# A change to a kernel

A Trainium2 kernel in Tile. Each change is traced through the code before it is run; then its result is given, and at the end why.

## The inputs

From the reference program:

~~~python
D_MODEL = 1024
BATCH = 1
SEQ = 1024
DEPTH = 1
DIFF_HEADS = 4
DIFF_HEAD_DIM = 64
DIFF_VAL_DIM = 2 * DIFF_HEAD_DIM
RET_HEADS = 4
RET_KEY_DIM = 64
RET_VAL_DIM = 128
D_FF = 256 * ((8 * D_MODEL // 3 + 255) // 256)
CONV_WIDTH = 3
Q_BLOCK = 128
RET_CHUNK = 128
NORM_EPS = 1e-6
SUBLN_EPS = 1e-5
SPLIT_SIZES = (
    DIFF_HEADS * DIFF_HEAD_DIM,
    DIFF_HEADS * DIFF_HEAD_DIM,
    DIFF_HEADS * DIFF_HEAD_DIM,
    DIFF_HEADS * DIFF_HEAD_DIM,
    DIFF_HEADS * DIFF_VAL_DIM,
    RET_HEADS * RET_KEY_DIM,
    RET_HEADS * RET_KEY_DIM,
    RET_HEADS * RET_VAL_DIM,
    RET_HEADS * RET_VAL_DIM,
    D_MODEL,
    D_MODEL,
)
D_IN = sum(SPLIT_SIZES)
kernel_name = 'hybrid_diffattn_retention_convffn'
_drawn_inputs = setup_inputs
def setup_inputs(seed: int = 0) -> dict:
    key = jax.random.key(seed)
    ks = jax.random.split(key, 20)
    L, D, F = DEPTH, D_MODEL, D_FF
    nrm = lambda k, shape, fan: jax.random.normal(k, shape, jnp.float32) * (fan ** -0.5)
    gain = lambda k, shape: 1.0 + 0.02 * jax.random.normal(k, shape, jnp.float32)
    return {
        'x': jax.random.normal(ks[0], (BATCH, SEQ, D), jnp.float32),
        'g_mix': gain(ks[1], (L, D)),
        'w_in': nrm(ks[2], (L, D, D_IN), D),
        'lam_q1': 0.1 * jax.random.normal(ks[3], (L, DIFF_HEAD_DIM), jnp.float32),
        'lam_k1': 0.1 * jax.random.normal(ks[4], (L, DIFF_HEAD_DIM), jnp.float32),
        'lam_q2': 0.1 * jax.random.normal(ks[5], (L, DIFF_HEAD_DIM), jnp.float32),
        'lam_k2': 0.1 * jax.random.normal(ks[6], (L, DIFF_HEAD_DIM), jnp.float32),
        'g_diff_sub': gain(ks[7], (L, DIFF_VAL_DIM)),
        'w_diff_proj': nrm(ks[8], (L, DIFF_HEADS * DIFF_VAL_DIM, D), DIFF_HEADS * DIFF_VAL_DIM),
        'w_ret_proj': nrm(ks[9], (L, RET_HEADS * RET_VAL_DIM, D), RET_HEADS * RET_VAL_DIM),
        'w_out': nrm(ks[10], (L, D, D), D),
        'g_ffn': gain(ks[11], (L, D)),
        'w_up': nrm(ks[12], (L, D, 2 * F), D),
        'conv_w': nrm(ks[13], (L, CONV_WIDTH, 2 * F), CONV_WIDTH),
        'conv_b': 0.01 * jax.random.normal(ks[14], (L, 2 * F), jnp.float32),
        'w_down': nrm(ks[15], (L, F, D), F),
        'g_final': gain(ks[16], (D,)),
    }
def setup_inputs(seed=0):
    import zlib
    import numpy as np
    out = dict(_drawn_inputs(seed))
    spreads = {}
    factors = {'lam_q1': 4.679,
     'lam_k1': 3.392,
     'lam_q2': 8.0,
     'g_diff_sub': 6.256,
     'g_ffn': 4.07,
     'conv_b': 8.0,
     'g_final': 2.861}
    for name, (base, spread) in spreads.items():
        noise = np.random.default_rng([zlib.crc32(name.encode()), seed]).standard_normal(out[name].shape)
        drawn = base * np.exp(spread * noise) if base else spread * noise
        out[name] = __import__('jax').numpy.asarray(drawn.astype(out[name].dtype))
    for name, factor in factors.items():
        out[name] = (out[name] * factor).astype(out[name].dtype)
    return out
~~~

## The kernel

This version passes the check below. Parts that the changes do not touch are left out, as marked.

~~~python
# ... lines 1 to 5 stand in the diff
from concourse import mybir
from concourse._compat import with_exitstack
F32 = mybir.dt.float32
F32R = mybir.dt.float32r
AF = mybir.ActivationFunctionType
ALU = mybir.AluOpType
PSUM = bass.MemoryType.PSUM
P = 128
S = 1024
D = 1024
NST = S // P
KB = D // P
NH = 4
HD = 64
DV = 128
DFF = 2816
NF = DFF // P
# ... lines 23 to 30 left out
BUFS = {
    "h0": 8, "h1": 8, "vo": 6, "br": 9, "c": 4, "s": 6, "g": 1, "wraw": 2, "whi": 2, "wlo": 2, "at": 3, "kd": 2, "st": 2,
}
PAR_SUB = 2 * NF * 4
PAR_GAIN = PAR_SUB + 1
PAR_N = PAR_GAIN + 3 * KB
# ... lines 37 to 50 left out
def _unit_columns(w, cols):
    k = w.shape[0] // P
    return w[:, cols].reshape(k, P, len(cols)).transpose(1, 0, 2).reshape(P, k * len(cols))
def _weights(w_in, w_diff, w_ret, w_out, w_up, w_down):
    units = {}
    out = []
    def add(name, block):
# ... lines 58 to 74 left out
    blocks = [np.arange(j * P, (j + 1) * P) for j in range(KB)]
# ... lines 76 to 84 left out
        for q, (row, c) in enumerate(((lo, 0), (hi, 0), (lo, 512), (hi, 512))):
# ... lines 86 to 110 left out
def hybrid_block(ctx: ExitStack, tc: tile.TileContext, units, xT, wall, lams, pars, consts, dist, out):
    nc = tc.nc
    one = ctx.enter_context(tc.tile_pool(name="one", bufs=1))
    tp = ctx.enter_context(tc.tile_pool(name="tp", bufs=2))
    dram = ctx.enter_context(tc.tile_pool(name="dram", bufs=1, space=bass.MemoryType.DRAM))
    small = ctx.enter_context(tc.tile_pool(name="small", bufs=4))
    def t4(tag, name, dt=F32, shape=(P, 1024)):
        return tp.tile(list(shape), dt, tag=tag, name=name, bufs=BUFS[tag])
# ... lines 119 to 126 left out
    eps_n, eps_s = eps[:, 0:1], eps[:, 1:2]
    def gain(i, k):
        at = PAR_GAIN + i * KB + k
        return par[:, at : at + 1]
    def split(src, hi, lo, engine=nc.vector):
        nc.scalar.activation(hi, src, AF.Copy)
        engine.tensor_tensor(lo, src, hi.bitcast(F32), op=ALU.subtract)
    class Queue:
        last = None
        def load(self, out, in_):
            with tc.issue_after(self.last):
                inst = nc.sync.dma_start(out=out, in_=in_)
            self.last = inst.ins
        def load_unit(self, out, name):
            at, width = units[name]
            self.load(out, wall[at : at + P * width].rearrange("(p c) -> p c", p=P))
    queue = Queue()
    table = one.tile([P, 1], F32, name="table")
    def weight(name, tag=None, engine=nc.vector, parts=1):
        n = "_".join(map(str, name))
        at, width = units[name]
        raw = t4("wraw", f"raw_{n}")
        if isinstance(tag, list):
            hi, lo = tag
        elif tag:
            hi, lo = (t4(tag, f"{a}_{n}", F32R) for a in ("hi", "lo"))
        else:
            hi, lo = (t4(f"w{a}", f"{a}_{n}", F32R) for a in ("hi", "lo"))
        block = wall[at : at + P * width].rearrange("(p c) -> p c", p=P)
        for i in range(parts):
            cs = slice(i * width // parts, (i + 1) * width // parts)
            queue.last = nc.sync.dma_start(out=raw[:, cs], in_=block[:, cs]).ins
            split(raw[:, cs], hi[:, cs], lo[:, cs], engine)
        return hi, lo
    def product(ps, terms):
        n = 3 * len(terms)
        i = 0
        for (wh, wl), (ah, al) in terms:
            for w, a in ((wh, ah), (wh, al), (wl, ah)):
                nc.tensor.matmul(ps, w, a, start=i == 0, stop=i == n - 1)
                i += 1
    def channel_major(ps, w, act, n, c):
        cs = slice(c * 512, (c + 1) * 512)
        product(ps, [(tuple(t[:, k * P : (k + 1) * P] for t in w), tuple(t[:, cs] for t in act(k))) for k in range(n)])
    hT = [[t4(f"h{e}", f"hT{e}_{k}", F32R) for k in range(KB)] for e in range(2)]
# ... lines 172 to 179 stand in the diff
                nc.scalar.activation(self.ssum, src, AF.Square)
# ... lines 181 to 189 stand in the diff
                nc.tensor.matmul(
                    tiny[:, i : i + 1], self.ssum[:, i * P : (i + 1) * P], ones[:, 0:1], start=True, stop=True
                )
            nc.scalar.activation(r, tiny[:, :n], AF.Sqrt, bias=eps_n, scale=1.0 / D)
            nc.vector.reciprocal(r, r)
            return r
    def across(r, ps, name):
        n = r.shape[1]
        diag = t4("at", f"diag_{name}", shape=(P, 512))
        for i in range(n):
            nc.vector.tensor_scalar(diag[:, i * P : (i + 1) * P], ident, r[:, i : i + 1], None, op0=ALU.mult)
        nc.tensor.matmul(ps, ones, diag[:, : n * P], start=True, stop=True)
        return ps
    with ExitStack() as first:
        pp = first.enter_context(tc.tile_pool(name="pp", bufs=2, space=PSUM))
# ... lines 205 to 208 left out
        va = [t4("vo", f"va{h}", shape=(P, NST, DV)) for h in range(NH)]
        ssum = t4("g", "ssum")
        first_ps = [psum("gxbr", f"ps_va0_{i}")[:, 0:256] for i in range(NST)]
        squares = [Squares(ssum, slice(c * 512, (c + 1) * 512), f"x{c}") for c in range(2)]
        u = []
        w = None
        for k in range(KB):
            xt = t4("s", f"x{k}")
            tag = "br" if k < 4 else "c" if k < 6 else "vo" if k < 7 else "s"
            hi, lo = (t4(tag, f"u{e}{k}", F32R) for e in range(2))
            for c in range(0, S, 512 if k == 0 else S):
                cs = slice(c, c + (512 if k == 0 else S))
# ... lines 221 to 223 left out
                nc.scalar.activation(hi[:, cs], xt[:, cs], AF.Copy, scale=gain(0, k))
                nc.vector.scalar_tensor_tensor(
                    lo[:, cs], xt[:, cs], gain(0, k), hi[:, cs].bitcast(F32), op0=ALU.mult, op1=ALU.subtract
                )
            u.append((hi, lo))
            for st in range(NST):
                a = [t[:, st * P : (st + 1) * P] for t in u[k]]
                b = [t[:, k % 2 * 256 : (k % 2 + 1) * 256] for t in w]
                for n, (i, j) in enumerate(((0, 0), (0, 1), (1, 0))):
                    nc.tensor.matmul(first_ps[st], a[i], b[j], start=k + n == 0, stop=k == KB - 1 and n == 2)
            for sq in squares:
                sq.add(xt[:, sq.cs])
            if k == 3:
                nc.sync.dma_start(out=cst, in_=consts)
        def to_va(st, p, ps):
            for h in range(2 * p, 2 * p + 2):
                nc.scalar.activation(va[h][:, st, :], ps[:, h % 2 * DV : (h % 2 + 1) * DV], AF.Copy)
# ... lines 241 to 243 left out
        rows = [across(rst_x[c], psum("r", f"row_x{c}"), f"x{c}") for c in range(2)]
# ... lines 245 to 300 left out
        def gemm(name, tags, nm, done, engine=nc.vector):
# ... lines 302 to 329 left out
        def attention(h, qs, ks):
            oa.append(t4("vo", f"oa{h}", shape=(P, NST, DV)))
            for i in (3, 7, 6, 5, 4, 2, 1, 0):
                width = (i + 1) * P
                row = small.tile([P, 9], F32, tag="row", name=f"row{h}_{i}")
                z, rz, mn, ratio = row[:, 0:2], row[:, 2:4], row[:, 4:8], row[:, 8:9]
                ss = []
                for m in range(2):
                    s = t4("s", f"s{h}_{i}_{m}")
                    low_ = 3e38
                    for c in range(0, width, 512):
# ... lines 341 to 347 left out
                        at = mn[:, 2 * m + (c > 0) : 2 * m + (c > 0) + 1]
# ... lines 349 to 361 left out
                for k0 in range(0, i + 1, 4):
# ... lines 363 to 366 left out
                    at = t4("at", f"at{h}_{i}_{k0}", shape=(P, 512))
# ... lines 368 to 390 left out
        def retention_gate(h):
            t = t4("br" if h < 2 else "s", f"sgr{h}")
            def silu(cs, ps):
                nc.scalar.activation(t[:, cs], ps, AF.Sigmoid)
                nc.vector.tensor_tensor(t[:, cs], t[:, cs], ps, op=ALU.mult)
# ... lines 396 to 409 left out
        def branch(o, ssq, of, nm, tags, finish):
# ... lines 411 to 417 left out
            for h in range(NH):
                hi, lo = (t4(tags[h], f"{nm}{e}{h}", F32R) for e in range(2))
# ... lines 420 to 440 left out
        for c in range(NST):
# ... lines 442 to 472 left out
            kd = t4("kd", f"kd{c}", shape=(P, 256))
            nc.vector.tensor_tensor(
                kd.rearrange("p (h d) -> p h d", h=NH), pk.rearrange("p (h d) -> p h d", h=NH),
                kd_c.broadcast_to([P, NH, HD]), op=ALU.mult,
            )
            pu = psum("r", f"pu{c}")
            for p in range(2):
                vs = slice(p * 256, (p + 1) * 256)
                nc.tensor.matmul(pu[:, vs], kd[:, p * P : (p + 1) * P], v[:, vs], start=True, stop=True)
            new = t4("st", f"state{c}", shape=(P, 2, DV))
            for h, p, rows, hs in heads:
                if c:
                    nc.vector.scalar_tensor_tensor(
                        new[rows, p, :], state[rows, p, :], math.exp(float(LOG_G[h]) * P), pu[rows, hs], op0=ALU.mult, op1=ALU.add
                    )
                else:
                    nc.vector.tensor_copy(new[rows, p, :], pu[rows, hs])
# ... lines 490 to 492 left out
        def gated(j, names, b, g):
            gemm((names[0], j), "gx", f"{names[0]}{j}", lambda cs, ps: nc.scalar.activation(g[:, cs], ps, AF.Sigmoid))
            w = weight((names[1], j))
            for c in range(2):
                cs = slice(c * 512, (c + 1) * 512)
                ps = psum("gx", f"ps{names[1]}{j}_{c}")
                channel_major(ps, w, lambda k: b[k], NH, c)
                nc.vector.tensor_tensor(g[:, cs], g[:, cs], ps, op=ALU.mult)
        merged = [t4("br" if j < 5 else "s" if j < 7 else "vo", f"merged{j}") for j in range(KB)]
        for j in range(KB):
            gated(j, ("ga", "pa"), aT, merged[j])
        def finish_r(h, pt, hi, lo, cs):
            y = t4("at", f"y{h}_{cs.start}", shape=(P, 512))
            nc.vector.tensor_tensor(y, pt, sgr[h][:, cs], op=ALU.mult)
            split(y, hi, lo)
        rT = branch(orr, ssq_r, lambda h, st: orr[st // 2][:, st % 2 * NH + h, :], "r", ("c", "c", "br", "br"), finish_r)
        HK = KB // 2
        t12 = []
        for j in (0, 4, 1, 5, 2, 6, 3, 7):
            g = t4("s", f"gr{j}")
            gated(j, ("gt", "pr"), rT, g)
            nc.vector.tensor_tensor(merged[j], merged[j], g, op=ALU.add)
            if j >= HK:
                b11, b12, b22 = merged[j - HK][:, 0:512], merged[j - HK][:, 512:], merged[j][:, 512:]
                t12.append(t4("vo", f"t12_{j - HK}"))
                t1, t2 = t12[-1][:, 0:512], t12[-1][:, 512:]
                nc.vector.tensor_tensor(t1, b12, b11, op=ALU.subtract)
                nc.vector.tensor_tensor(t2, b22, t1, op=ALU.subtract)
                nc.gpsimd.tensor_tensor(b12, b22, b12, op=ALU.subtract)
    pq = ctx.enter_context(tc.tile_pool(name="pq", bufs=4, space=PSUM, reuse_waits="tile"))
# ... lines 523 to 532 stand in the diff
        for (w, at), a in zip(ws, acts):
            for x, y in ((0, 0), (0, 512), (512, 0)):
                nc.tensor.matmul(
                    ps[:, cols], w[:, x + at : x + at + P], a[:, y + cols.start : y + cols.stop],
# ... lines 537 to 550 stand in the diff
            self.tiles = ({}, {})
            self.s24 = {}
        def load(self, k, q):
            tiles = self.tiles[q % 2]
            if q < 2:
                tiles[k] = t4(self.tags[q][k], f"{self.name}{'uv'[q]}{k}")
# ... lines 557 to 638 stand in the diff
    }
    def into(x, squares, complete=None):
        def evict(p, d, ps, cols):
# ... lines 642 to 648 stand in the diff
                        sq.add(y[:, sq.cs])
# ... lines 650 to 684 stand in the diff
        for k in range(HK):
            wo.load(k, q)
    for d in range(KB):
# ... lines 688 to 861 stand in the diff
    wall = np.concatenate([b.ravel() for b in blocks])
    lams = np.concatenate([a[n].reshape(HD) for n in ("lam_q1", "lam_k1", "lam_q2", "lam_k2")])
    lams = np.ascontiguousarray(np.broadcast_to(lams[None], (P, 4 * HD)))
    taps = np.concatenate([a["conv_w"][0], a["conv_b"]], axis=0)
    taps = taps.reshape(4, 2, NF, P).transpose(3, 1, 2, 0).reshape(P, 8 * NF)
    gains = np.stack([g.reshape(KB, P) for g in (a["g_mix"], a["g_ffn"], a["g_final"])])
    gains = gains.transpose(2, 0, 1).reshape(P, 3 * KB)
    pars = np.ascontiguousarray(np.concatenate([taps, a["g_diff_sub"].reshape(P, 1), gains], axis=1))
    consts, dist = _constants()
    arrays = {
        "x": np.ascontiguousarray(a["x"].reshape(S, D).T), "wall": wall, "lams": lams, "pars": pars,
        "consts": consts, "dist": dist,
    }
    return units, arrays
def build(units, arrays):
    import concourse.bacc as bacc
    nc = bacc.Bacc("TRN2", target_bir_lowering=False, num_devices=1)
    args = [nc.dram_tensor(f"in_{n}", a.shape, mybir.dt.from_np(a.dtype), kind="ExternalInput").ap() for n, a in arrays.items()]
    out = nc.dram_tensor("out_0", (D, S), F32, kind="ExternalOutput").ap()
    with tile.TileContext(nc, schedule_with_timeline_sim=True) as tc:
        hybrid_block(tc, units, *args, out)
    return nc
def kernel(**inputs):
    from concourse.bass_utils import run_bass_kernel_spmd
# ... lines 886 to 888 left out
    return np.ascontiguousarray(r.results[0]["out_0"].T).reshape(1, S, D)
~~~

## The check

Each version is built for the chip and then run in the instruction-level simulator with its race detector on. The run must end, and the outputs must be finite and agree with the reference within bounds. A version can fail by a data race, a semaphore race, a deadlock, NaN or inf, wrong values, a read of memory that it has not written, or a refusal by the build. The simulator fills memory that was never written with NaN and refuses most reads of bytes that still belong to an earlier tile. Tile gives a tile its slot at its first write; tiles of one tag take their slots in the order in which the code first writes them, while other ready work may be reordered; a deadlock over slots is found when the kernel is built.

## Change 1, to the kernel above

~~~diff
--- before.py
+++ after.py
@@ -1,5 +1,6 @@
 import math
 from contextlib import ExitStack
+from functools import partial
 import numpy as np
 import concourse.bass as bass
 import concourse.tile as tile
@@ -172,8 +173,13 @@
     def of_h(k):
         return [t[k] for t in hT]
     class Squares:
-        def __init__(self, ssum, cs, name, engine=nc.gpsimd, last=1):
-            self.ssum, self.n, self.cs, self.name, self.engine, self.last = ssum[:, cs], 0, cs, name, engine, last
+        def __init__(self, ssum, cs, name, defer=False):
+            self.ssum, self.n, self.cs, self.name, self.defer = ssum[:, cs], 0, cs, name, defer
+            self.waiting = []
+        def flush(self):
+            for sq, engine in self.waiting:
+                engine.tensor_tensor(self.ssum, self.ssum, sq, op=ALU.add)
+            self.waiting = []
         def add(self, src):
             self.n += 1
             if self.n == 1:
@@ -181,9 +187,12 @@
                 return
             sq = t4("at", f"sq_{self.name}_{self.n}", shape=(P, self.cs.stop - self.cs.start))
             nc.scalar.activation(sq, src, AF.Square)
-            engine = nc.vector if self.n > KB - self.last else self.engine
-            engine.tensor_tensor(self.ssum, self.ssum, sq, op=ALU.add)
+            self.flush()
+            self.waiting.append((sq, nc.vector if self.defer or self.n == KB else nc.gpsimd))
+            if not self.defer:
+                self.flush()
         def rstd(self, tiny):
+            self.flush()
             n = (self.cs.stop - self.cs.start) // P
             r = small.tile([P, 4], F32, tag="rst", name=f"rst_{self.name}", bufs=2)[:, :n]
             for i in range(n):
@@ -523,10 +532,6 @@
     first_half, second_half = slice(0, 512), slice(512, S)
     def bank(tag, name):
         return pq.tile([P, 512], F32, tag=tag, name=name)
-    def form(tag, src, name, engine=nc.vector):
-        t = t4(tag, name, F32R)
-        split(src, t[:, 0:512], t[:, 512:], engine)
-        return t
     def part(ps, ws, acts, start, stop, cols=slice(0, 512)):
         n = 3 * len(ws)
         i = 0
@@ -537,14 +542,48 @@
                     start=start and i == 0, stop=stop and i == n - 1, skip_group_check=True,
                 )
                 i += 1
-    def sub(out, a, b, engine=nc.gpsimd):
+    def sub(out, a, b, engine=nc.vector):
         engine.tensor_tensor(out, a, b, op=ALU.subtract)
-    def plus(out, a, b, engine=nc.gpsimd):
+    def plus(out, a, b, engine=nc.vector):
         engine.tensor_tensor(out, a, b, op=ALU.add)
+    def copy(out, a):
+        nc.scalar.activation(out, a, AF.Copy)
+    class Form:
+        def __init__(self, tag, src, name):
+            self.tag, self.src, self.name = tag, src, name
+        def hi(self):
+            self.t = t4(self.tag, self.name, F32R)
+            self.x = self.src()
+            copy(self.t[:, 0:512], self.x)
+        def lo(self, engine=nc.vector):
+            sub(self.t[:, 512:], self.x, self.t[:, 0:512].bitcast(F32), engine)
     n_forms = [0]
-    def weight_form(src, name, engine=nc.vector):
+    def weight_form(src, name):
         n_forms[0] += 1
-        return form(("whi", "wlo")[n_forms[0] % 2], src, name, engine)
+        return Form(("whi", "wlo")[n_forms[0] % 2], src, name)
+    class Step:
+        def __init__(self, label, mm, load=(), sums=(), forms=(), pre=(), post=()):
+            self.label, self.mm, self.load, self.sums, self.forms = label, mm, list(load), list(sums), list(forms)
+            self.pre, self.post = list(pre), list(post)
+    LOAD, SUMS, HI, LO = 9, 4, 3, 2
+    steps, index = [], {}
+    def step(label, *args, **kwargs):
+        index[label] = len(steps)
+        steps.append(Step(label, *args, **kwargs))
+    def spread(first, last, ops):
+        i, j = (index[x] if isinstance(x, tuple) else x for x in (first, last))
+        for n, op in enumerate(ops):
+            steps[i + n * (j + 1 - i) // len(ops)].post.append(op)
+    def issue():
+        n = len(steps)
+        for i in range(-LOAD, n):
+            for ahead, ops in (
+                (LOAD, lambda s: s.load), (SUMS, lambda s: s.sums), (HI, lambda s: [f.hi for f in s.forms]),
+                (LO, lambda s: [f.lo for f in s.forms]), (0, lambda s: s.pre + [s.mm] + s.post),
+            ):
+                if 0 <= i + ahead < n:
+                    for op in ops(steps[i + ahead]):
+                        op()
     class Resident:
         def __init__(self, name, first, second, sums):
             self.name, self.tags, self.sums = name, (first, second), sums
@@ -557,82 +596,84 @@
             queue.load_unit(tiles[k][:, q // 2 * 512 : q // 2 * 512 + 512], (self.name, k, q))
         def sum2(self, k):
             u, v = (t[k] for t in self.tiles)
+            sub(u[:, 0:512], u[:, 0:512], u[:, 512:])
             if k % 2 == 0:
                 self.pair = t4(self.sums, f"{self.name}s2_{k}")
             self.s24[k] = self.pair[:, k % 2 * 512 : k % 2 * 512 + 512]
-            sub(self.s24[k], v[:, 512:], u[:, 0:512], nc.vector)
-            return self.s24[k]
+            sub(self.s24[k], v[:, 512:], u[:, 0:512])
+        def sum1(self, k):
+            u, v = (t[k] for t in self.tiles)
+            plus(u[:, 512:], u[:, 512:], v[:, 512:])
     class Loaded(Resident):
-        def __call__(self, p, k):
+        def loads(self, p, k):
+            return []
+        def prepare(self, p, k):
+            if p == 6:
+                self.sum2(k)
+            if p == 5:
+                self.sum1(k)
+            if p == 3:
+                sub(self.s24[k], self.tiles[1][k][:, 0:512], self.s24[k])
+        def side(self, p, k):
+            u, v = (t[k] for t in self.tiles)
+            s = self.s24.get(k)
+            return {1: u[:, 0:512], 7: u[:, 0:512], 2: v[:, 0:512], 4: v[:, 512:], 6: s, 3: s, 5: u[:, 512:]}[p]
+    class Streamed(Resident):
+        def loads(self, p, k):
+            return [partial(self.load, k, q) for q in {1: (0,), 2: (1, 2), 6: (3,)}.get(p, ())]
+        def prepare(self, p, k):
+            if p in (1, 2):
+                return
             u, v = (t[k] for t in self.tiles)
             if p == 6:
-                sub(u[:, 0:512], u[:, 0:512], u[:, 512:], nc.vector)
-                return self.sum2(k)
+                self.sum2(k)
             if p == 5:
-                plus(u[:, 512:], u[:, 512:], v[:, 512:], nc.vector)
-                return u[:, 512:]
+                self.sum1(k)
+            if p == 7:
+                sub(v[:, 0:512], v[:, 0:512], v[:, 512:])
             if p == 3:
-                sub(self.s24[k], v[:, 0:512], self.s24[k], nc.vector)
-                return self.s24[k]
-            return {1: u[:, 0:512], 7: u[:, 0:512], 2: v[:, 0:512], 4: v[:, 512:]}[p]
-    class Streamed(Resident):
-        def __call__(self, p, k):
-            if p == 1:
-                self.load(k, 0)
-                return self.tiles[0][k][:, 0:512]
-            if p == 2:
-                self.load(k, 1)
-                self.load(k, 2)
-                return self.tiles[1][k][:, 0:512]
-            u, v = (t[k] for t in self.tiles)
-            if p == 6:
-                self.load(k, 3)
-                sub(u[:, 0:512], u[:, 0:512], u[:, 512:], nc.vector)
-                return self.sum2(k)
-            if p == 5:
-                plus(u[:, 512:], u[:, 512:], v[:, 512:], nc.vector)
-                return u[:, 512:]
-            if p == 7:
-                sub(v[:, 0:512], v[:, 0:512], v[:, 512:], nc.vector)
-            if p == 3:
-                plus(v[:, 0:512], v[:, 0:512], u[:, 0:512], nc.vector)
-            return {7: u[:, 0:512], 3: v[:, 0:512], 4: v[:, 512:]}[p]
-    def seven_parts(name, order, n, weights, acts, tag, evict, tails=(), before=(), loads=()):
-        a = b = None
+                plus(v[:, 0:512], v[:, 0:512], u[:, 0:512])
+        def side(self, p, k):
+            u = self.tiles[0][k]
+            if p in (1, 7, 5):
+                return u[:, 512:] if p == 5 else u[:, 0:512]
+            return self.s24[k] if p == 6 else self.tiles[1][k][:, 512:] if p == 4 else self.tiles[1][k][:, 0:512]
+    def seven_parts(name, order, n, weights, act_loads, act_sums, act_side, tag, evict, tails):
+        banks = {}
+        def matmuls(p, forms, k, ds, cols, last):
+            if k == 0:
+                for d in range(4):
+                    if p in (1, 2, 5):
+                        banks["a" if p == 1 else "b", d] = bank("a" if p == 1 else "b", f"{name}{p}_{d}")
+            for d in ds:
+                ps = banks["a" if p in (1, 6, 7, 4) else "b", d]
+                part(ps, [(w.t, d * P) for w, _ in forms], [a.t for _, a in forms], p in (1, 2, 5) and k == 0, last, cols)
+        def out(p, d, cols):
+            evict(p, d, banks["a" if p in (1, 6, 7, 4) else "b", d], cols)
         for p in order:
-            if p in before:
-                before[p]()
-            if p == 1:
-                a = [bank("a", f"{name}_a{d}") for d in range(4)]
-            if p in (2, 5):
-                b = [bank("b", f"{name}_b{p}_{d}") for d in range(4)]
-            ps = a if p in (1, 6, 7, 4) else b
-            n_last, columns = tails[p] if p in tails else (0, [slice(0, 512)])
-            ws, las = [], []
+            n_last, columns = tails[p] if p in tails else (0, ())
+            late = []
             for k in range(n):
-                w = weight_form(weights(p, k), f"w{name}{p}_{k}")
-                act = form(tag(p, k), acts(p, k), f"a{name}{p}_{k}")
+                forms = (
+                    weight_form(partial(weights.side, p, k), f"w{name}{p}_{k}"),
+                    Form(tag(p, k), partial(act_side, p, k), f"a{name}{p}_{k}"),
+                )
+                load = weights.loads(p, k) + act_loads(p, k)
+                sums = [partial(weights.prepare, p, k), *act_sums(p, k)]
                 if k < n - n_last:
-                    for d in range(4):
-                        part(ps[d], [(w, d * P)], [act], p in (1, 2, 5) and k == 0, k == n - 1)
+                    post = [partial(out, p, d, slice(0, 512)) for d in range(4)] if k == n - 1 else []
+                    mm = partial(matmuls, p, [forms], k, range(4), slice(0, 512), k == n - 1)
+                    step((name, p, k), mm, load, sums, forms, post=post)
                 else:
-                    ws.append(w)
-                    las.append(act)
-            if p in loads:
-                loads[p]()
-            for cols in columns:
+                    late.append((forms, load, sums))
+            for c, cols in enumerate(columns):
                 for d in range(4):
-                    if ws:
-                        part(ps[d], [(w, d * P) for w in ws], las, False, True, cols)
-                    evict(p, d, ps[d], cols)
-    x2, x2_saved = [], []
-    def merged_side(p, k):
-        b11, b12 = (merged[k][:, c] for c in (first_half, second_half))
-        b21, b22 = (merged[k + HK][:, c] for c in (first_half, second_half))
-        t1, t2 = t12[k][:, 0:512], t12[k][:, 512:]
-        if p == 5:
-            sub(t2, b21, t2)
-        return {1: b11, 2: b21, 6: t2, 5: t1, 7: b12, 3: b22, 4: t2}[p]
+                    mine = late if c + d == 0 else []
+                    mm = partial(matmuls, p, [f for f, _, _ in late], n - 1, [d], cols, True)
+                    step(
+                        (name, p, "d", c, d), mm, [x for _, y, _ in mine for x in y], [x for _, _, y in mine for x in y],
+                        [x for y, _, _ in mine for x in y], post=[partial(out, p, d, cols)],
+                    )
     TARGET = {
         1: (0, first_half, 0), 2: (0, first_half, 1), 6: (0, second_half, 0), 5: (4, second_half, 0),
         7: (4, second_half, 1), 3: (0, second_half, 1), 4: (4, first_half, 1),
@@ -642,7 +683,7 @@
             block, cs, done = TARGET[p]
             y = x[block + d]
             cs = slice(cs.start + cols.start, cs.start + cols.stop)
-            plus(y[:, cs], y[:, cs], ps[:, cols], nc.vector)
+            plus(y[:, cs], y[:, cs], ps[:, cols])
             if done:
                 for sq in squares:
                     if sq.cs.start < cs.stop and cs.start < sq.cs.stop:
@@ -650,35 +691,23 @@
                 if complete:
                     complete(block + d, cs)
         return evict
+    class Norm:
+        def __init__(self, sq):
+            self.sq, self.n = sq, sq.cs.stop - sq.cs.start
+        def start(self):
+            self.sq.flush()
+        def column(self):
+            self.ps = bank("b", f"row_{self.sq.name}")[:, : self.n]
+            self.r = self.sq.rstd(self.ps[:, 0:4])
+        def across(self):
+            across(self.r, self.ps, self.sq.name)
+            self.row = t4("at", f"rowsb_{self.sq.name}", shape=(P, self.n))
+            copy(self.row, self.ps)
+    x2, x2_saved = [], []
     n1, n2 = second_half, first_half
-    SIDES = {1: "h1", 2: "br", 5: "br", 6: "h0", 7: "h0", 3: "c", 4: "h1"}
-    sides = {}
-    def side(p, k, src):
-        sides[p, k] = form("br" if (p, k) == (3, HK - 1) else SIDES[p], src, f"f{p}_{k}")
-    def normalize_x2(k, cs, row):
-        nc.vector.scalar_tensor_tensor(x2[k][:, cs], x2[k][:, cs], gain(1, k), row, op0=ALU.mult, op1=ALU.mult)
-    def norm_row(sq):
-        r = sq.rstd(bank("b", f"tiny_{sq.name}"))
-        return across(r, bank("b", f"row_{sq.name}")[:, : sq.cs.stop - sq.cs.start], sq.name)
     ssum = t4("vo", "ssum2")
-    squares = [Squares(ssum, cs, f"f{i}", nc.vector) for i, cs in enumerate((first_half, second_half))]
-    AHEAD = 3
-    def raw_up(name, f, tag, note=""):
-        t = t4(tag, f"raw_{name}{f}{note}")
-        queue.load_unit(t, (name, f))
-        return t
-    rows, first_raw = {}, []
-    def before_part_2():
-        for f in range(AHEAD):
-            first_raw.append(raw_up("zg", f, ("wraw", "wraw", "h0")[f], "e"))
-        rows[1] = norm_row(squares[1])
-        for k in range(HK):
-            normalize_x2(k, n1, rows[1])
-            side(1, k, x2[k][:, n1])
-    def before_part_4():
-        for k in range(HK):
-            normalize_x2(HK + k, n1, rows[1])
-            side(2, k, x2[HK + k][:, n1])
+    squares = [Squares(ssum, cs, f"f{i}", defer=True) for i, cs in enumerate((first_half, second_half))]
+    norm1, norm2 = Norm(squares[1]), Norm(squares[0])
     tc.keep_in_program_order(nc.scalar.activation(table, eps_n, AF.Sqrt))
     wo = Loaded("wo", ["g", "wraw", "wraw", "h0"], ["h0"] * HK, "h0")
     for q in (0, 2, 1, 3):
@@ -688,174 +717,267 @@
         x2.append(t4("h1" if d < HK else "s", f"x2_{d}"))
         x2_saved.append(dram.tile([P, S], F32, name=f"x2_saved{d}"))
         queue.load(x2[d], xT[d * P : (d + 1) * P, :])
+    def merged_side(p, k):
+        b11, b12 = (merged[k][:, c] for c in (first_half, second_half))
+        b21, b22 = (merged[k + HK][:, c] for c in (first_half, second_half))
+        t1, t2 = t12[k][:, 0:512], t12[k][:, 512:]
+        return {1: b11, 2: b21, 6: t2, 5: t1, 7: b12, 3: b22, 4: t2}[p]
+    def merged_sum4(k):
+        t2 = t12[k][:, 512:]
+        sub(t2, merged[k + HK][:, first_half], t2, nc.gpsimd)
     seven_parts(
-        "wo", (1, 6, 5, 7, 3, 2, 4), HK, wo, merged_side, lambda p, k: "h0" if p == 1 and k < 2 else "c",
+        "wo", (1, 6, 5, 7, 3, 4, 2), HK, wo, lambda p, k: [],
+        lambda p, k: [partial(merged_sum4, k)] if p == 7 else [], merged_side,
+        lambda p, k: "h0" if p == 1 and k < 2 else "c",
         into(x2, squares, lambda d, cs: nc.sync.dma_start(out=x2_saved[d][:, cs], in_=x2[d][:, cs])),
-        tails={p: (2, [slice(0, 512)]) for p in (3, 2, 4)}, before={2: before_part_2, 4: before_part_4},
+        {p: (2, [slice(0, 512)]) for p in (3, 4, 2)},
     )
+    SIDES = {1: "h1", 2: "br", 5: "br", 6: "h0", 7: "h0", 3: "c", 4: "h1"}
+    sides = {
+        (p, k): Form("br" if (p, k) == (3, HK - 1) else SIDES[p], None, f"f{p}_{k}") for p in SIDES for k in range(HK)
+    }
+    def b(i, j, k):
+        return x2[k + (HK if i == 2 else 0)][:, n1 if j == 1 else n2]
+    def side_ops(p, k, src):
+        def hi():
+            sides[p, k].src = src
+            sides[p, k].hi()
+        return [hi, lambda: sides[p, k].lo()]
+    def normalized(i, j, k):
+        def go():
+            y, row = b(i, j, k), (norm1 if j == 1 else norm2).row
+            at = k + (HK if i == 2 else 0)
+            nc.vector.scalar_tensor_tensor(y, y, gain(1, at), row, op0=ALU.mult, op1=ALU.mult)
+        return go
+    t1 = {}
+    def sum_t1(k):
+        if k % 2 == 0:
+            t1[k] = t4("s", f"t1_{k}")
+            t1[k], t1[k + 1] = t1[k][:, 0:512], t1[k][:, 512:]
+        sub(t1[k], b(1, 2, k), b(1, 1, k))
+    def raw_up(raws, name, f, tag, note=""):
+        raws[f] = t4(tag, f"raw_{name}{f}{note}")
+        queue.load_unit(raws[f], (name, f))
+    EARLY, AHEAD = 4, 3
     cw = par[:, 0 : 8 * NF].rearrange("p (s f c) -> p s f c", s=2, c=4)
-    def up_part(ps, p, w, start, stop):
-        part(ps, [(w, k * P) for k in range(HK)], [sides[p, k] for k in range(HK)], start, stop)
-    def up_first(f, raw, engine=nc.vector):
-        a = bank("a", f"up_a{f}")
-        z = t4("vo", f"zg_{f}")
-        up_part(a, 1, weight_form(raw[:, 0:512], f"wf1_{f}", engine), True, True)
-        nc.scalar.activation(z[:, n1], a, AF.Copy)
-        return a, z
-    def up_second(f, raw, z, engine=nc.vector):
-        b = bank("b", f"up_b{f}")
-        up_part(b, 2, weight_form(raw[:, 512:], f"wf2_{f}", engine), True, True)
-        plus(z[:, n1], z[:, n1], b, nc.vector)
-    def up_fifth(f, s1):
-        b = bank("b", f"up_c{f}")
-        up_part(b, 5, weight_form(s1, f"wf5_{f}"), True, True)
-        return b
-    def up_rest(f, raw_g, raw_u, a, zg, b=None, before=lambda p: None):
-        a11, a12, a21, a22 = raw_g[:, 0:512], raw_g[:, 512:], raw_u[:, 0:512], raw_u[:, 512:]
-        engine = nc.gpsimd if b else nc.vector
-        sub(a11, a11, a21, engine)
-        s2 = t4("at", f"s2_{f}", shape=(P, 512))
-        sub(s2, a22, a11, engine)
-        plus(a21, a21, a22, engine)
-        sub(a12, a12, s2, engine)
-        s1, s3, s4 = a21, a11, a12
-        before(6)
-        up_part(a, 6, weight_form(s2, f"wf6_{f}"), False, True)
-        nc.scalar.activation(zg[:, n2], a, AF.Copy)
-        if b is None:
-            b = up_fifth(f, s1)
-        zu = t4("vo", f"zu_{f}")
-        nc.scalar.activation(zu[:, n2], b, AF.Copy)
-        before(7)
-        up_part(a, 7, weight_form(s3, f"wf7_{f}"), False, True)
-        plus(zu[:, n2], zu[:, n2], a, nc.vector)
-        before(3)
-        up_part(b, 3, weight_form(s4, f"wf3_{f}"), False, True)
-        plus(zg[:, n2], zg[:, n2], b, nc.vector)
-        before(4)
-        up_part(a, 4, weight_form(a22, f"wf4_{f}"), False, True)
-        nc.scalar.activation(zu[:, n1], a, AF.Copy)
-        return zg, zu
-    def conv(z, side, f):
-        y = t4("s", f"y{side}_{f}")
-        t = cw[:, side, f, :]
-        nc.scalar.activation(y, z, AF.Identity, bias=t[:, 3:4], scale=t[:, 2:3])
-        nc.vector.scalar_tensor_tensor(y[:, 2:], z[:, : S - 2], t[:, 0:1], y[:, 2:], op0=ALU.mult, op1=ALU.add)
-        nc.vector.scalar_tensor_tensor(y[:, 1:], z[:, : S - 1], t[:, 1:2], y[:, 1:], op0=ALU.mult, op1=ALU.add)
-        return y
+    raw_e, raw_s, raw_g, raw_u = {}, {}, {}, {}
+    bank_a, bank_b, bank_c, zg, zu, s2, u3 = ({} for _ in range(7))
+    def up_matmuls(ps, p, w, start):
+        part(ps, [(w.t, k * P) for k in range(HK)], [sides[p, k].t for k in range(HK)], start, True)
+    def up_step(f, p, src, banks, start, load=(), sums=(), post=()):
+        w = weight_form(src, f"wf{p}_{f}")
+        tag = "a" if banks is bank_a else "b"
+        def mm():
+            if start:
+                banks[f] = bank(tag, f"up{p}_{f}")
+            up_matmuls(banks[f], p, w, start)
+        step(("up", f, p), mm, load, sums, [w], post=post)
+    def up_first(f, early):
+        def z1():
+            zg[f] = t4("vo", f"zg_{f}")
+            copy(zg[f][:, n1], bank_a[f])
+        tag = ("wraw", "wraw", "h0", "h0")[f] if early else "s"
+        up_step(f, 1, lambda: raw_e[f][:, 0:512], bank_a, True, [partial(raw_up, raw_e, "zg", f, tag, "e")], post=[z1])
+    def up_second(f):
+        up_step(
+            f, 2, lambda: raw_e[f][:, 512:], bank_b, True, post=[lambda: plus(zg[f][:, n1], zg[f][:, n1], bank_b[f])]
+        )
+    def up_fifth(f, raws, early):
+        a21, a22 = (lambda: raws[f][:, 0:512]), (lambda: raws[f][:, 512:])
+        def zu2():
+            zu[f] = t4("vo", f"zu_{f}")
+            copy(zu[f][:, n2], bank_c[f])
+        up_step(
+            f, 5, a21, bank_c, True, [partial(raw_up, raws, "zu", f, "c", "e")] if early else (),
+            [lambda: plus(a21(), a21(), a22())], [] if early else [zu2],
+        )
+        return zu2
+    def up_rest(f):
+        a11, a12, a21, a22 = (
+            (lambda raws=raws, cs=cs: raws[f][:, cs])
+            for raws, cs in ((raw_g, first_half), (raw_g, second_half), (raw_u, first_half), (raw_u, second_half))
+        )
+        def sums6():
+            sub(a11(), a11(), a21())
+            s2[f] = t4("at", f"s2_{f}", shape=(P, 512))
+            sub(s2[f], a22(), a11())
+        def u2():
+            copy(zg[f][:, n2], bank_a[f])
+        def zu2_u3():
+            if f < EARLY:
+                zu2()
+            u3[f] = t4("at", f"u3_{f}", shape=(P, 512))
+            copy(u3[f], bank_a[f])
+        tags = ("wraw", "wraw") if f % 2 == 0 else ("g", "c")
+        load = [partial(raw_up, raws, n, f, t) for raws, n, t in zip((raw_g, raw_u), ("zg", "zu"), tags)]
+        up_step(f, 6, lambda: s2[f], bank_a, False, load, [sums6], [u2])
+        if f >= EARLY:
+            zu2 = up_fifth(f, raw_u, False)
+        else:
+            zu2 = fifth[f]
+        up_step(f, 7, a11, bank_a, False, post=[zu2_u3])
+        up_step(
+            f, 3, lambda: s2[f], bank_c, False, sums=[lambda: sub(s2[f], a12(), s2[f])],
+            post=[
+                lambda: plus(zu[f][:, n2], zu[f][:, n2], u3[f]),
+                lambda: plus(zg[f][:, n2], zg[f][:, n2], bank_c[f]),
+            ],
+        )
+        up_step(f, 4, a22, bank_a, False, post=[lambda: copy(zu[f][:, n1], bank_a[f])])
+    for f in range(EARLY):
+        up_first(f, True)
+    for f in range(EARLY):
+        up_second(f)
+    fifth = [up_fifth(f, raw_s, True) for f in range(EARLY)]
+    for f in range(NF):
+        up_rest(f)
+        if EARLY <= f + AHEAD < NF:
+            up_first(f + AHEAD, False)
+            up_second(f + AHEAD)
     FK = NF // 2
-    saved = {}
+    saved, y_of = {}, {}
     def save(p, k, src):
         saved[p, k] = dram.tile([P, 512], F32, name=f"act{p}_{k}")
         nc.sync.dma_start(out=saved[p, k], in_=src)
-    even = [None]
-    def gate(f, z):
-        yg, yu = (conv(z[i], i, f) for i in range(2))
-        nc.scalar.activation(yg, yg, AF.Silu)
-        nc.vector.tensor_tensor(yg, yg, yu, op=ALU.mult)
-        k = f // 2
-        if f % 2 == 0:
-            even[0] = yg
-            save(1, k, yg[:, first_half])
-            return
-        b11, b12 = even[0][:, first_half], even[0][:, second_half]
-        b21, b22 = yg[:, first_half], yg[:, second_half]
-        save(2, k, b21)
-        save(3, k, b22)
-        ta, tb = t4("s", f"ta{k}"), t4("s", f"tb{k}")
-        t1, t2, t3, t4n = ta[:, 0:512], ta[:, 512:], tb[:, 0:512], tb[:, 512:]
-        sub(t1, b12, b11)
-        sub(t2, b22, t1)
-        sub(t3, b22, b12)
-        sub(t4n, b21, t2)
-        for p, t in ((5, t1), (6, t2), (7, t3), (4, t4n)):
-            save(p, k, t)
-    rows[0] = norm_row(squares[0])
-    started = {f: up_first(f, first_raw[f]) for f in range(AHEAD)}
-    up_second(0, first_raw[0], started[0][1])
-    t1 = []
-    for k in range(HK):
-        normalize_x2(k, n2, rows[0])
-        t1.append(t4("at", f"t1_{k}", shape=(P, 512)))
-        sub(t1[k], x2[k][:, n2], x2[k][:, n1], nc.vector)
-        side(5, k, t1[k])
-        if k < AHEAD - 1:
-            up_second(k + 1, first_raw[k + 1], started[k + 1][1])
-        normalize_x2(HK + k, n2, rows[0])
-        b11, b12, b22 = x2[k][:, n1], x2[k][:, n2], x2[HK + k][:, n2]
-        sub(b11, b22, t1[k], nc.vector)
-        sub(b12, b22, b12)
-    fifth = {}
-    for f in range(AHEAD):
-        raw = raw_up("zu", f, "c", "e")
-        plus(raw[:, 0:512], raw[:, 0:512], raw[:, 512:], nc.vector)
-        fifth[f] = up_fifth(f, raw[:, 0:512])
-    def other_sides(p):
-        for k in range(HK):
-            if p == 6:
-                side(6, k, x2[k][:, n1])
-            if p == 7:
-                side(7, k, x2[k][:, n2])
-            if p == 3:
-                side(3, k, x2[HK + k][:, n2])
-            if p == 4:
-                t4k = x2[HK + k][:, n1]
-                sub(t4k, t4k, x2[k][:, n1])
-                side(4, k, t4k)
-    z = {}
-    for f in range(NF):
-        raw_g, raw_u = raw_up("zg", f, "wraw"), raw_up("zu", f, "wraw")
-        def before(p):
-            if f == 0:
-                other_sides(p)
-            elif p == 7:
-                gate(f - 1, z.pop(f - 1))
-        z[f] = up_rest(f, raw_g, raw_u, *started.pop(f), fifth.pop(f, None), before)
-        g = f + AHEAD
-        if g < NF:
-            raw = raw_up("zg", g, ("g", "c")[f % 2], "e")
-            started[g] = up_first(g, raw)
-            up_second(g, raw, started[g][1])
-    gate(NF - 1, z.pop(NF - 1))
-    tc.keep_in_program_order(nc.scalar.activation(table, eps_n, AF.Sqrt))
+    def gate_ops(f):
+        y = {}
+        def conv(side, j):
+            z = (zg, zu)[side][f]
+            t = cw[:, side, f, :]
+            if j == 2:
+                y[side] = t4("s", f"y{side}_{f}")
+                nc.scalar.activation(y[side], z, AF.Identity, bias=t[:, 3:4], scale=t[:, 2:3])
+                return
+            n = 2 - j
+            nc.vector.scalar_tensor_tensor(
+                y[side][:, n:], z[:, : S - n], t[:, j : j + 1], y[side][:, n:], op0=ALU.mult, op1=ALU.add
+            )
+        def silu():
+            nc.scalar.activation(y[0], y[0], AF.Silu)
+            if f == NF - 1:
+                nc.scalar.activation(table, eps_n, AF.Sqrt)
+        def gated_block():
+            nc.vector.tensor_tensor(y[0], y[0], y[1], op=ALU.mult)
+            y_of[f] = y[0]
+            k = f // 2
+            if f % 2 == 0:
+                save(1, k, y[0][:, first_half])
+            else:
+                save(2, k, y[0][:, first_half])
+                save(3, k, y[0][:, second_half])
+        def sums(j):
+            k = f // 2
+            even, odd = y_of[f - 1], y_of[f]
+            b11, b12, b21, b22 = even[:, first_half], even[:, second_half], odd[:, first_half], odd[:, second_half]
+            if j == 0:
+                y["t"] = t4("s", f"t12g_{k}")
+            ta, tb = y["t"][:, 0:512], y["t"][:, 512:]
+            out, p, q, r = ((ta, b12, b11, 5), (tb, b22, ta, 6), (b12, b22, b12, 7), (b11, b21, tb, 4))[j]
+            sub(out, p, q, nc.gpsimd)
+            save(r, k, out)
+        ops = [
+            [partial(conv, 0, 2)], [partial(conv, 0, 0), partial(conv, 1, 2)], [partial(conv, 0, 1), silu],
+            [partial(conv, 1, 0)], [partial(conv, 1, 1)], [gated_block], [],
+        ]
+        if f % 2:
+            ops[6] = [partial(sums, 0), partial(sums, 1)]
+            ops.append([partial(sums, 2), partial(sums, 3)])
+        return ops
     x3 = []
-    def load_x3(blocks):
-        def go():
-            for d in blocks:
-                x3.append(t4("vo" if d < 6 else "s", f"x3_{d}"))
-                queue.load(x3[d], x2_saved[d])
-        return go
-    n_acts = [0]
-    def gated_side(p, k):
-        tag = ("wraw", "g", "wraw", "c")[n_acts[0] % 4]
-        n_acts[0] += 1
-        t = t4(tag, f"act{p}_{k}_in")[:, 0:512]
-        queue.load(t, saved[p, k])
-        return t
-    ssum = t4("s", "ssum3")
+    def load_x3(d):
+        x3.append(t4("vo" if d < 6 else "s", f"x3_{d}"))
+        queue.load(x3[d], x2_saved[d])
+    gated = {}
+    def load_gated(p, k):
+        gated[p, k] = t4(("wraw", "g", "wraw", "c")[len(gated) % 4], f"act{p}_{k}_in")[:, 0:512]
+        queue.load(gated[p, k], saved[p, k])
     columns = [slice(0, 256), slice(256, 512)]
-    squares = [Squares(ssum, cs, f"y{i}", nc.vector) for i, cs in enumerate((*columns, second_half))]
-    def finish(i):
-        cs = squares[i].cs
-        n = cs.stop - cs.start
-        row = norm_row(squares[i])
-        row_sb = t4("at", f"row_y{i}", shape=(P, n))
-        nc.scalar.activation(row_sb, row, AF.Copy)
-        for d in (4, 0, 5, 1, 6, 2, 7, 3):
-            y = x3[d][:, cs]
+    ssum_y = []
+    up = [["h1"] * 4 + ["br"] * 4 + ["h0"] * 3, ["h0"] + ["br"] * 4 + ["h0"] * 4 + ["br", "h1"]]
+    wd = Streamed("wd", *up, "h1")
+    squares_y = []
+    seven_parts(
+        "wd", (1, 2, 6, 5, 7, 3, 4), FK, wd, lambda p, k: [partial(load_gated, p, k)], lambda p, k: [],
+        lambda p, k: gated[p, k], lambda p, k: "c", into(x3, squares_y), {4: (3, columns)},
+    )
+    def begin_y():
+        ssum = t4("s", "ssum3")
+        squares_y.extend(Squares(ssum, cs, f"y{i}", defer=True) for i, cs in enumerate((*columns, second_half)))
+    norm_y = {}
+    def finish_ops(i):
+        def column():
+            norm_y[i] = Norm(squares_y[i])
+            norm_y[i].start()
+            norm_y[i].column()
+        def scaled(d):
+            cs = squares_y[i].cs
+            y, row = x3[d][:, cs], norm_y[i].row
             if d < 3:
                 nc.scalar.activation(y, y, AF.Copy, scale=gain(2, d))
-                nc.gpsimd.tensor_tensor(y, y, row_sb, op=ALU.mult)
+                nc.gpsimd.tensor_tensor(y, y, row, op=ALU.mult)
             else:
                 nc.vector.scalar_tensor_tensor(y, y, gain(2, d), row, op0=ALU.mult, op1=ALU.mult)
             nc.sync.dma_start(out=out[d * P : (d + 1) * P, cs], in_=y)
-    up = [["h1"] * 4 + ["br"] * 4 + ["h0"] * 3, ["h0"] + ["br"] * 4 + ["h0"] * 4 + ["br", "h1"]]
-    seven_parts(
-        "wd", (1, 2, 6, 5, 7, 3, 4), FK, Streamed("wd", *up, "h1"), gated_side, lambda p, k: "c", into(x3, squares), tails={4: (3, columns)},
-        before={4: lambda: finish(2)}, loads={1: load_x3(range(4)), 5: load_x3(range(4, KB))},
+        return column, lambda: norm_y[i].across(), [partial(scaled, d) for d in (4, 0, 5, 1, 6, 2, 7, 3)]
+    def at(label, *ops):
+        steps[index[label]].post.extend(ops)
+    def ahead_of(label, *ops):
+        steps[index[label]].pre.extend(ops)
+    at(("wo", 4, 0), norm1.start)
+    ahead_of(("wo", 4, "d", 0, 0), norm1.column)
+    ahead_of(("wo", 4, "d", 0, 2), norm1.across)
+    spread(
+        ("wo", 4, "d", 0, 2), ("wo", 2, "d", 0, 3),
+        [x for k in range(HK) for x in (normalized(1, 1, k), *side_ops(1, k, partial(b, 1, 1, k)))],
     )
-    finish(0)
-    finish(1)
+    spread(
+        ("wo", 2, "d", 0, 1), ("up", 2, 1),
+        [x for k in range(HK) for x in (normalized(2, 1, k), *side_ops(2, k, partial(b, 2, 1, k)))],
+    )
+    at(("wo", 2, "d", 0, 3), norm2.start)
+    ahead_of(("up", 1, 1), norm2.column)
+    ahead_of(("up", 2, 1), norm2.across)
+    spread(
+        ("up", 2, 1), ("up", 2, 2),
+        [
+            x for k in range(HK)
+            for x in (normalized(1, 2, k), partial(sum_t1, k), *side_ops(5, k, lambda k=k: t1[k]))
+        ],
+    )
+    spread(
+        ("up", 2, 2), ("up", 2, 5),
+        [
+            x for k in range(HK)
+            for x in (
+                normalized(2, 2, k), lambda k=k: sub(b(1, 1, k), b(2, 2, k), t1[k]),
+                lambda k=k: sub(b(1, 2, k), b(2, 2, k), b(1, 2, k), nc.gpsimd),
+                lambda k=k: sub(b(2, 1, k), b(2, 1, k), b(1, 1, k), nc.gpsimd),
+                *side_ops(6, k, partial(b, 1, 1, k)),
+            )
+        ],
+    )
+    for p, first, last, src in (
+        (7, ("up", 1, 5), ("up", 3, 5), (1, 2)), (3, ("up", 3, 5), ("up", 0, 6), (2, 2)),
+        (4, ("up", 0, 6), ("up", 0, 7), (2, 1)),
+    ):
+        spread(first, last, [x for k in range(HK) for x in side_ops(p, k, partial(b, *src, k))])
+    for f in range(NF):
+        for j, ops in enumerate(gate_ops(f)):
+            steps[index["up", f, 4] + j + 1].post.extend(ops)
+    steps[index["wd", 2, 0]].load = [partial(load_x3, d) for d in range(4)] + steps[index["wd", 2, 0]].load
+    steps[index["wd", 5, 0]].load = [partial(load_x3, d) for d in range(4, KB)] + steps[index["wd", 5, 0]].load
+    at(("wd", 1, FK - 1), begin_y)
+    column, row, rest = finish_ops(2)
+    ahead_of(("wd", 4, 1), column)
+    ahead_of(("wd", 4, 2), row)
+    spread(("wd", 4, 2), ("wd", 4, 7), rest)
+    column, row, rest = finish_ops(0)
+    ahead_of(("wd", 4, "d", 1, 2), column)
+    at(("wd", 4, "d", 1, 3), row, *rest)
+    column, row, rest = finish_ops(1)
+    at(("wd", 4, "d", 1, 3), column, row, *rest)
+    with tc.manual_schedule(engines={getattr(mybir.EngineType, n) for n in ("PE", "DVE", "Activation", "Pool")}):
+        issue()
 def arrange(inputs):
     a = {k: np.asarray(v) for k, v in inputs.items()}
     units, blocks = _weights(a["w_in"][0], a["w_diff_proj"][0], a["w_ret_proj"][0], a["w_out"][0], a["w_up"][0], a["w_down"][0])
~~~

### Trace

1. The diff in order:
   - `Squares` gains `defer` and `waiting`, with `sq` in tag "at" (3 slots).
   - `form` is replaced by `Form.hi` (ScalarE copy) and `Form.lo` (VectorE subtract).
   - `Step`, `spread` and `issue` arrive, with leads LOAD 9, SUMS 4, HI 3, LO 2.
   - `sum2`, `sum1`, `prepare` and `side` are split for `Loaded` and `Streamed`.
   - `seven_parts` emits steps. Its banks are "a" and "b", 4 each.
   - `Norm` copies its row into "at".
   - The wo order becomes 1,6,5,7,3,4,2, and `merged_sum4` moves.
   - The x2 sides, `up_step`, `up_rest` and the gate ops are rebuilt. EARLY is 4, and s2 and u3 use "at".
   - wd and the final norms are rebuilt, and everything is issued under `manual_schedule`.

2. Step numbers. For wo, p=1 is 0-3, 6 is 4-7, 5 is 8-11 and 7 is 12-15. Part 3 is 16,17 plus tails 18-21, part 4 is 22,23 plus 24-27, and part 2 is 28,29 plus 30-33. For up, p=1 of f=0..3 is 34-37, p=2 is 38-41 and p=5 is 42-45. Then `up_rest(0)` is 46 (p6), 47 (p7), 48 (p3), 49 (p4), and `up_rest(1)` is 50-53. Next come 54 and 55 for f=4 parts 1 and 2, and `up_rest(2)` is 56-59.

3. wo in-place sums. Does `sum2` overwrite `u[:, 0:512]` before form 1 has read it? `sum2(k)` is emitted at i=k, and the part 1 `lo` at i=k-2. `sum1` for k=0 is emitted at 4, after `sum2` at 0. The p=3 rewrite of `s24` is emitted at 12,13,14, while p=6's last `lo` is at 5. `merged_sum4` rewrites t2 at 8-11, also after 5. All are closed by these positions.

4. Weight form slots, whi and wlo with 2 each. At i=15 both late forms of step 18 are allocated while forms 15, 16 and 17 live, which is five tiles on four slots. ScalarE then waits for PE's step 15. That matmul needs only its `lo`, emitted at i=13, so no cycle forms. At i=21 the form of step 24 waits for matmul 21, whose operands are likewise already emitted.

5. Tag "at" around the norms. `sq_f0_2` is taken at 25, and diag and row of norm1 before 26. `sq_f0_3` at 26 waits for diag, freed by the `ones` matmul emitted ahead of it. Later adds hold the row, one waiting sq and one new sq, which is 3. Norm2 at 36 takes diag and the new row, after the old row's last reader at 35, so at most 3 again. No cycle appears.

6. PSUM. Norm1 takes a "b" bank at 24, after part 3's evictions, and the row copy at 26 frees it before part 2 takes four at 28. `bank_c` for f=0..3 fills "b" from 42 to 45. f=4 asks for one at 55, after f=0's part 3 at 48. `bank_a` for f=4 at 54 follows f=0's part 4 at 49. Closed.

7. h0, h1, c and vo.
   - h1: side 4 reuses x2[0..3], last read by side 7, which is placed by (1,5) to (3,5) and precedes side 4's range.
   - c: `raw_u[1]` and three side-3 tiles make four, once the `raw_s` forms are read.
   - vo: at 54 the live set is zu0, zg1, zg2, zg3, zu1, zg4, which is six. zg0 was last read at 52.
   - h0: the last two side-7 tiles wait for `raw_e[2]` and `raw_e[3]`, whose part 2 `lo` is emitted by 39.

   These fit on the printed lines.

8. up sums: is `s2[f]` still S2 when both halves of form 6 have read it? `sums6` creates it: `sub(s2[f], a22(), a11())`, emitted at index(6)-4. Part 3 reuses the tile: `sums=[lambda: sub(s2[f], a12(), s2[f])]`, emitted at index(3)-4. Form 6 reads it in `hi` at index(6)-3 and in `lo` at index(6)-2, where `lo` is `sub(self.t[:, 512:], self.x, self.t[:, 0:512]...)` and `self.x` is the same tile.

9. Middle trip, f=5 (not early). Order is 6,5,7,3,4, so index(3) = index(6)+3. The rewrite falls at index(6)-1, one trip after `lo`. Correct there, and the same holds up to f=21.

10. First trip, f=0. There `up_fifth` is not called inside `up_rest`, because `fifth[f]` was made earlier. Order is 6,7,3,4, so index(3) = 48 = index(6)+2. At i=42 s2 is formed, and at i=43 `hi` copies S2. At i=44 the tuple in `issue` runs (SUMS), then HI, then (LO). SUMS of step 48 writes `s2 = a12 - s2`, which is S4. Then LO of step 46 computes `s2 - hi`, that is S4 - hi(S2).

11. Can ordering rescue it? Both operations are VectorE instructions on the same tile. The dependency tracking keeps the later read behind the earlier write, in program order. So there is no race, and the wrong value is read deterministically. hi(S2) + (S4 - hi(S2)) equals S4, so `part` multiplies side 6 by roughly S4 where S2 is meant.

12. Extent. `up_rest` for f=0,1,2,3 all have the gap of 2 (f=1: rewrite at 46, `lo` for step 50 at 48-2+2=48).

13. Correction of f=1: index(6)=50 and index(3)=52, so the rewrite is at 48 and `lo` at 48, again SUMS first. For f=0..3 bank a then carries a wrong product into `u2` (zg first half), u3 (zu first half) and the part 4 result. S2 and S4 are both full-size weight combinations, so these pre-activations are wrong by their own magnitude. Four of 22 feature blocks enter w_down, which moves x3 and the output far beyond rounding. Values stay finite, since everything read was written.

14. Remaining places. In the x2 sums, t1, t2, t3, t4 are emitted in that order after side 1 and side 2 have been read. The gate sums of an odd f precede the next gate's conv within the shared step. wd uses n=11, so the sums of one part trail the previous part's `lo` by many steps. New gpsimd subtracts touch only SBUF. Reads of PSUM are one per VectorE instruction.

15. Weighing. No slot cycle or unwritten read was found on the printed lines. The S2 overwrite is certain on every schedule for f=0..3, because emission order fixes it. The forecast is finite but wrong outputs.

Verdict before the run: it gives wrong values (chance of passing: 5 in 100).

### Result

The version deadlocked.

~~~text
DeadlockException: Deadlock detected!
Tile act1_5_in_9498 (needed by I-9499, InstDMACopy from kernel.py::139) is waiting for a slot of tag 'g' of pool 'tp' (bufs=1); all of that tag's slots are held by act1_1_in_9403.
Tile wd1_3_9621 (needed by I-9631, InstMatmult from kernel.py::540) is waiting for a slot of tag 'a' of pool 'pq' (bufs=4); all of that tag's slots are held by up1_21_9211, wd1_0_9618, wd1_1_9619, wd1_2_9620.
If the tiles on a line above must be live at the same time, raise bufs= for their tag or give some of them another tag.
  line 1009, in kernel: nc = build(units, arrays)
  line 1003, in build: with tile.TileContext(nc, schedule_with_timeline_sim=True) as tc:
~~~

## Trying a fix

The message has `act1_5_in` waiting for tag "g", held by `act1_1_in`. `load_gated` gives `act1_7_in` tag "c", which the act forms also use. With W the step ("wd", 1, 0), `LOAD` emits `act1_7_in` at W-2, before `HI` emits the k=1 act form there. That form must follow it in "c"; its DMA follows `act1_5_in` in `queue`; `act1_5_in` needs `act1_1_in`, freed only by that form. ScalarE likely sticks there, so the copy freeing `up1_21` never runs and `wd1_3` waits. The lead of 9 set this off. Separating raw acts from "c" breaks the cycle and keeps the lead; "wraw" and "g" give three slots. Separately, step 10's overwrite of `s2` for f below `EARLY` needs S4 written elsewhere: `a12`.

~~~diff
--- before.py
+++ after.py
@@ -818,5 +818,5 @@
         up_step(f, 7, a11, bank_a, False, post=[zu2_u3])
         up_step(
-            f, 3, lambda: s2[f], bank_c, False, sums=[lambda: sub(s2[f], a12(), s2[f])],
+            f, 3, a12, bank_c, False, sums=[lambda: sub(a12(), a12(), s2[f])],
             post=[
                 lambda: plus(zu[f][:, n2], zu[f][:, n2], u3[f]),
@@ -890,5 +890,5 @@
     gated = {}
     def load_gated(p, k):
-        gated[p, k] = t4(("wraw", "g", "wraw", "c")[len(gated) % 4], f"act{p}_{k}_in")[:, 0:512]
+        gated[p, k] = t4(("wraw", "g", "wraw")[len(gated) % 3], f"act{p}_{k}_in")[:, 0:512]
         queue.load(gated[p, k], saved[p, k])
     columns = [slice(0, 256), slice(256, 512)]
~~~

Act n now waits only for the `lo` of form n-3, emitted at trip n-5, two trips before its own `hi`. Four "c" slots then serve the forms alone. `s2` stays S2 until both halves of form 6 have read it; `raw_g` lives until part 3's `lo`, before its slot's next owner is needed. The risk is a later fault in the final norms, where waiting squares, diag and row share three "at" slots; counted, they fit. Chance of passing: 77 in 100.

The patched version passed the check.

The build now orders all instructions and the outputs agree, though the patched version was not run on a chip. No run tested either hunk alone. The patch cures the deadlock, giving up the fourth raw slot but not the lead of 9. "waits only for the `lo` of form n-3" is too strong: acts 0 to 2 follow `up_rest`'s raws. "two trips before" fails at part 4's last two acts: one trip lies between for the first of them, and both share a trip for the second.

## Why change 1 failed

The rule is the check's: tiles of one tag are first written in code order. Here that order on "c" is joined to the order that `issue_after` gives the queue, and together with the waits for freed slots, here the one slot of "g", they must hold no cycle. Before the change, `gated_side` emitted each load directly before its own form, so every earlier form already stood ahead of it in "c".

The second fault's rule is that a tile formed in two halves must keep its source until `lo` has read it. The old kernel kept S2 and wrote S4 into `a12`.

On a chip. The build stops while the instructions are being ordered, so no program exists and nothing reaches a chip.

The trace in hindsight. No step visited `load_gated`. Step 7 counted "c" only around f=1 ("`raw_u[1]` and three side-3 tiles make four"), and step 14 passed over wd with "the sums of one part trail the previous part's `lo`". Step 7 judged by slot counts, step 14 looked at when wd's sums overwrite what a form reads, and neither set wd's loads against its forms. Step 15 then stated that no slot cycle was found, and its forecast of a run with finite but wrong outputs was false. Listing wd's loads and forms in first-write order on "c", beside the queue's order and the form that frees the one slot of "g", would have shown the cycle.

Steps 8 to 13 found a genuine second fault, for f=0..3. The build stopped first, so its effect was never run. The patched version lacks it: part 3 now uses `a12`, and `s2[f]` is left intact. Step 12's "rewrite at 46" for f=1 was wrong; step 13 gives 48.

To carry over. When loads on one chained queue are issued many steps ahead and share a tag with the tiles that consume them, write out first-write order per tag beside queue order and the use that frees each slot, and look for a cycle, not only at slot counts.
